# A change to a kernel

A Trainium2 kernel in raw Bass. Each change is traced through the code before it is run; then its result is given, and at the end why.

## The inputs

From the reference program:

~~~python
D_MODEL = 1024
BATCH = 1
SEQ = 256
DEPTH = 2
CTX_LEN = 256
GRID_W = 64
MLA_HEADS = 4
QK_NOPE = 64
QK_ROPE = 32
V_DIM = 64
Q_LORA = 256
KV_LORA = 128
ATTN_W = MLA_HEADS * V_DIM
Q_BLOCK = 128
ROPE_BASE = 10000.0
AXIS_DIM = QK_ROPE // 2
AXIS_FREQS = AXIS_DIM // 2
CONV_W = 256
CONV_K = 31
FOURIER_W = 256
FOURIER_GROUPS = 4
FOURIER_GDIM = FOURIER_W // FOURIER_GROUPS
SGU_W = 256
SGU_GROUPS = 4
SGU_GDIM = SGU_W // SGU_GROUPS
CHUNK = 128
MIX_W = ATTN_W + CONV_W + FOURIER_W + SGU_W
Q_OFF = 0
KV_OFF = Q_OFF + Q_LORA
ROPE_OFF = KV_OFF + KV_LORA
CONV_OFF = ROPE_OFF + QK_ROPE
FOUR_OFF = CONV_OFF + 2 * CONV_W
SGU_OFF = FOUR_OFF + FOURIER_W
GATE_OFF = SGU_OFF + 2 * SGU_W
IN_DIM = GATE_OFF + MIX_W
RMS_EPS = 1e-6
LN_EPS = 1e-5
N_MIX_HEADS = 16
HEAD_DIM = D_MODEL // N_MIX_HEADS
N_HEADS_DIL = 6
DILATED_PAIRS = ((128, 1), (512, 4), (2048, 16))
N_HEADS_DIFF = 4
DIFF_QK_DIM = HEAD_DIM // 2
N_HEADS_SB = 6
D_IN = sum(IN_SIZES)
D_FF = 2816
NORM_EPS = 1e-6
def setup_inputs(seed=0):
    out = dict(first_inputs(seed))
    for name, value in second_inputs(seed + 1).items():
        if name != "x":
            out[name + "_2"] = value
    return out
def setup_inputs(seed=0):
    import zlib
    import numpy as np
    out = dict(_drawn_inputs(seed))
    spreads = {}
    factors = {'ctx': 4.5,
     'b_ada': 3.865,
     'norm_g': 5.325,
     'q_norm_g': 8.0,
     'kv_norm_g': 8.0,
     'conv_b': 8.0,
     'conv_ln_g': 8.0,
     'conv_ln_b': 35.131,
     'b_pw': 25.939,
     'b_fourier': 23.341,
     'sgu_ln_g': 8.0,
     'sgu_ln_b': 8.0,
     'diff_subln_gain_2': 14.577}
    for name, (base, spread) in spreads.items():
        noise = np.random.default_rng([zlib.crc32(name.encode()), seed]).standard_normal(out[name].shape)
        drawn = base * np.exp(spread * noise) if base else spread * noise
        out[name] = __import__('jax').numpy.asarray(drawn.astype(out[name].dtype))
    for name, factor in factors.items():
        out[name] = (out[name] * factor).astype(out[name].dtype)
    return out
~~~

## The kernel

This version passes the check below. Parts that the changes do not touch are left out, as marked.

~~~python
from contextlib import ExitStack
import numpy as np
import concourse.bass as bass
from concourse import mybir
F32 = mybir.dt.float32
F32R = mybir.dt.float32r
ACT = mybir.ActivationFunctionType
ALU = mybir.AluOpType
AXX = mybir.AxisListType.X
P = 128
D = 1024
KD = D // P
T = 256
# ... lines 14 to 17 left out
NOPE = 64
ROPE = 32
QK = NOPE + ROPE
# ... lines 21 to 23 left out
FG_DIM = 64
# ... lines 25 to 30 left out
N_DIL, N_DIFF, N_SB = 6, 4, 6
# ... lines 32 to 37 left out
SPLIT = 6
class Marks:
# ... lines 40 to 42 left out
    def sem(self, stage):
        if stage not in self.sems:
            self.sems[stage] = self.ctx.enter_context(self.nc.semaphore(stage))
        return self.sems[stage]
    def done(self, stage, *key):
        s = self.sem(stage)
        self.counts[stage] = self.counts.get(stage, 0) + 1
        self.table[(stage,) + key] = self.counts[stage]
        return s, 1
    def at(self, stage, *key):
        return self.sem(stage), self.table.get((stage,) + key, 1)
def constants():
# ... lines 55 to 62 left out
    scale = 1.0 / np.sqrt(T * FG_DIM)
# ... lines 64 to 97 left out
def projection_banks():
    out = []
    for L in range(2):
# ... lines 101 to 103 left out
        out.append({(n if len(n) > 1 else n[0]): i % 4 for i, n in enumerate(names)})
    return out
PB = projection_banks()
ADA_AT = (slice(0, 2), slice(32, 34))
ADA_STEP = [range(3 * i // 2, 3 * (i + 1) // 2) for i in range(8)]
YB = [{(t, h): 2 * t + h for t in range(4) for h in range(2)}, {(t, h): 4 + 2 * t + h for t in range(2) for h in range(2)}]
# ... lines 110 to 117 stand in the diff
    ctx = ExitStack()
    with ctx:
        def sb(name, shape, scope=ctx, dt=F32):
            return scope.enter_context(nc.sbuf_tensor(name, shape, dt))
        M = Marks(nc, ctx, table)
        done, at = M.done, M.at
        ring = sb("weight_ring", [P, RING, 2048])
        X = sb("residual", [P, 2, D])
        KB = sb("const_base", [P, C_END])
        vec = sb("vectors", [P, 3, P])
        vT = sb("vectors_T", [P, 3, P])
        CS = sb("silu_c", [P, 16])
# ... lines 130 to 167 left out
        CG = carve(4 * SEGP).rearrange("p (j s n) -> p j s n", j=2, s=2)
# ... lines 169 to 172 left out
        U = carve(1024).rearrange("p (j n) -> p j n", j=2)
# ... lines 174 to 176 left out
        V = fT.rearrange("p j n -> p (j n)").rearrange("p (t n) -> p t n", t=4)
        Pm = [w.rearrange("p t n -> p (t n)").rearrange("p (b n) -> p b n", b=2) for w in (VN, sq[:, 0:2, :])]
        PT = [w.rearrange("p j n -> p (j n)").rearrange("p (k n) -> p k n", k=4) for w in (U, csg)]
# ... lines 180 to 187 stand in the diff
        HBL = sb("hidden_low", [P, 2, T], dt=F32R)
        hbuf = sb("hidden", [P, 2, T])
        sgate = sb("silu_gate", [P, 2, T])
        alibi = sb("alibi", [P, 10, 384])
        FQ = sb("qk_feature_major", [P, 16, T])
        FV = sb("v_token_major", [P, 2, D])
        ZE = sb("mixer_maps", [P, 6, 384])
# ... lines 195 to 201 stand in the diff
        dft_n = KB[:, C_DN:C_DN + 1024].rearrange("p (s t n) -> p s t n", s=2, t=2)
        full, gap = KB[:, C_FULL:C_FULL + 384], KB[:, C_GAP:C_GAP + 384]
        rcos, rsin = KB[NOPE:QK, C_ROPE:C_ROPE + T], KB[NOPE:QK, C_ROPE + T:C_ROPE + 2 * T]
        B = [ctx.enter_context(nc.psum_tensor(f"bank{i}", [P, 512], F32)) for i in range(8)]
        slot_loaded = [M.sem(f"slot{i}_loaded") for i in range(RING)]
        s_silu, s_h, s_hh, s_hl = (M.sem(n) for n in ("silu_ready", "hidden_ready", "hidden_high_ready", "hidden_low_ready"))
        s_high, s_low, s_used = (M.sem(n) for n in ("unit_high_ready", "unit_low_ready", "unit_used"))
# ... lines 209 to 222 left out
        for L in range(2):
# ... lines 224 to 229 left out
        SITES = [("ffn", 0), ("mix", 0), ("ffn", 1), ("ffn", 2), ("mix", 1), ("ffn", 3)]
        for kind, n in SITES:
# ... lines 232 to 238 left out
        UNITS2, unit_base = [], []
        for kind, n in SITES:
# ... lines 241 to 252 left out
        for L in range(2):
# ... lines 254 to 268 left out
        def step(v, j, per):
            return v if j is None else j * per + v
        def y_out(i, t, hf):
            return (s_used, unit_base[i + 1]) if (t, hf) == (1, 1) else at("y_ready", "site", i, t, hf)
        def unit_source(U):
            n, half, kind = UNITS2[U]
            return cols(n)[:, :, half * P:(half + 1) * P] if kind == "c" else rows(n)[:, half, :]
        def unit_in(W, U):
            w = W[:, U % SPLIT, :]
            return w.rearrange("p (k n) -> p k n", k=8) if UNITS2[U][2] == "c" else w
        def at_slot(m, j=None):
            sem, count = filled(m)
            return sem, step(count, j, 16)
        block = ctx.enter_context(nc.Block())
        @block.sync
        def _(sp):
            def fill(n, src, w):
                if n - RING in last_unit:
                    sp.wait_ge(s_low, last_unit[n - RING] + 1)
                elif n >= RING:
                    sp.wait_ge(*at(*LAST[n - RING]))
                if n in two_part:
                    for q in range(2):
                        sp.dma_start(cols(n)[:, :, q * P:(q + 1) * P], src[q]).then_inc(slot_loaded[n % RING], 16)
                    return
                dst = cols(n, w) if w else rows(n)
                sp.dma_start(dst, src).then_inc(slot_loaded[n % RING], 16)
# ... lines 296 to 302 left out
            def ffn(idx):
# ... lines 304 to 309 left out
                with sp.Fori(0, FFN_PAIRS - 1) as j:
                    for q, src in enumerate((g, u, d)):
                        n = b0 + 3 + q
                        sp.wait_ge(s_low, j * 6 + (last_unit[n - RING] + 1))
                        s = src[bass.ds(j + 1, 1)]
                        dst = cols(n) if q < 2 else rows(n)
                        sp.dma_start(dst, s.rearrange("i p a n -> p (i a) n")).then_inc(slot_loaded[n % RING], 16)
# ... lines 317 to 328 left out
        def _(pool):
# ... lines 330 to 347 left out
            def layer(L):
# ... lines 349 to 353 left out
                for j in range(2):
                    for half in range(2):
                        src = w_uq[:, j, :].rearrange("p (h n) -> p h n", h=4)[:, :, NOPE:QK].rearrange("p h (a x f) -> p h a x f", a=2, x=2)[:, :, :, 1 - half, :]
                        dst = w_uqs[:, j, :].rearrange("p (h a x f) -> p h a x f", h=4, a=2, x=2)[:, :, :, half, :]
# ... lines 358 to 361 left out
                for half in range(2):
                    src = cols(n, 160)[:, :, P:P + ROPE].rearrange("p k (a x f) -> p k a x f", a=2, x=2)[:, :, :, 1 - half, :]
                    dst = w_krs.rearrange("p k (a x f) -> p k a x f", a=2, x=2)[:, :, :, half, :]
# ... lines 365 to 397 left out
            pool.wait_ge(*at("conv_out", 1, 1))
            load(alibi[:, :, :].rearrange("p h n -> p (h n)"), I["k_alibi"], "alibi_loaded")
            for i, (kind, n) in enumerate(SITES):
                if kind == "mix":
                    pool.wait_ge(M.sem("base_loaded"), 48)
                    for h in range(N_SB):
                        pool.wait_ge(*at("softplus_ready", n, h))
                        pool.tensor_tensor(ZP[:, h, :], ZP[:, h, :], full, ALU.mult).then_inc(*done("softplus_masked", n, h))
# ... lines 406 to 413 left out
        def _(act):
# ... lines 415 to 424 left out
            def ada_copy(L, s):
                act.wait_ge(*at("ada_rows", L, s))
                A(ada_row[ADA_AT[s % 2], :], B[6][ADA_AT[s % 2], 0:T], ACT.Copy).then_inc(*done("ada_copied", L, s))
            def norm(site, tiles):
# ... lines 429 to 435 left out
                A(stat[:, 8:8 + len(tiles)], stat[:, 0:len(tiles)], ACT.Sqrt, bias=eps[:, 0:1], scale=1.0 / D).then_inc(*done("rms_ready", *site))
            def layer(L):
# ... lines 438 to 442 left out
                for c in range(0, KD, 2):
# ... lines 444 to 446 left out
                    A(hT[:, c, T:TT], B[c % 4][:, T:TT], ACT.Identity, scale=adag[:, c, 1:2], bias=ada[:, c, 1:2]).then_inc(*done("hT_ready_act", "b1", L, c))
# ... lines 448 to 454 left out
                for j in range(2):
# ... lines 456 to 460 left out
                    src = B[PB[L]["a", j]][:, 0:nq].rearrange("p (s n) -> p s n", n=T)
                    A(CG[:, j, 0:nq // T, PAD:PAD + T], src, ACT.Copy).then_inc(*done("a_ready", L, j))
                act.wait_ge(*at("q_square_sum", L))
                A(rq[:, 0, 0:nq], B[6][:, 0:nq], ACT.Sqrt, bias=eps[:, 2:3], scale=float(QK) / 256).then_inc(*done("q_root", L))
                act.wait_ge(*at("kv_square_sum", L))
                A(rq[:, 1, :], B[7][:, :], ACT.Sqrt, bias=eps[:, 0:1], scale=1.0 / 128).then_inc(*done("kv_root", L))
# ... lines 467 to 469 left out
                for j in range(2):
                    act.wait_ge(*at("proj", L, "f", j))
                    A(fT[:, j, 0:nq], B[PB[L]["f", j]][:, 0:nq], ACT.Copy).then_inc(*done("f_ready", L, j))
                for j in range(2):
                    act.wait_ge(*at("proj", L, "u", j))
                    A(U[:, j, 0:nq], B[PB[L]["u", j]][:, 0:nq], ACT.Copy).then_inc(*done("u_ready", L, j))
# ... lines 476 to 480 left out
                for v in range(nq // T):
                    for hf in range(2):
                        act.wait_ge(*at("gate_rows", L, v, hf))
                        A(GB[:, v, hf * 512:(hf + 1) * 512], B[(2 * v + hf) % 4][:, :], ACT.Copy).then_inc(*done("gate_row_ready", L, v, hf))
                for h in range(HEADS):
# ... lines 486 to 490 left out
                    A(csg[NOPE:QK, h // 2, (h % 2) * T:(h % 2 + 1) * T], B[h % 2][NOPE:QK, 0:T], ACT.Copy).then_inc(*done("q_copied", L, h))
                for h in range(HEADS):
                    act.wait_ge(*at("k_heads", L, h))
                    act.wait_ge(*at("fourier_tok", L, 1))
                    A(K[0:NOPE, h, :], B[h % 2][0:NOPE, :], ACT.Copy).then_inc(*done("k_copied", L, h))
# ... lines 496 to 501 left out
                def transposed(i):
                    seg, h, par = UNITS[i] + (i % 2,)
                    keys = TT if seg == 0 else T
                    for qt in range(2):
                        act.wait_ge(*at("p_T", L, seg, h, qt))
                        A(PT[par][:, 0:keys // P, qt * P:(qt + 1) * P], B[2 + qt][:, 0:keys].rearrange("p (k n) -> p k n", n=P), ACT.Copy).then_inc(*done("pT_ready", L, seg, h, qt))
# ... lines 508 to 518 left out
                    A(sq[:, j, 0:nq], cacc[:, j, 0:nq], ACT.Square).then_inc(*done("conv_square", L, j))
                act.wait_ge(*at("conv_var", L))
                A(rq[:, 0, 0:nq], B[1][:, 0:nq], ACT.Sqrt, bias=eps[:, 1:2], scale=1.0 / 256).then_inc(*done("conv_root", L))
# ... lines 522 to 540 stand in the diff
                        act.wait_ge(*at("final_scaled", t))
                    else:
                        for hf in range(2):
# ... lines 544 to 546 left out
                A(stat[:, 8:10], stat[:, 0:2], ACT.Sqrt, bias=eps[:, 0:1], scale=1.0 / D).then_inc(*done("rms_ready", "site", i))
# ... lines 548 to 554 left out
            def site_tail(i):
                for t in range(2):
# ... lines 557 to 560 left out
                    A(stat[:, 28 + t:29 + t], stat[:, 26 + t:27 + t], ACT.Sqrt, bias=eps[:, 0:1], scale=1.0 / D).then_inc(*done("y_root", i, t))
            def ffn(i, n):
                f0 = n * FFN_CHUNKS
                def silu(par, ready, free):
                    act.wait_ge(s_used, ready)
# ... lines 566 to 568 left out
                def hidden_high(par, ready, used, j=None):
                    act.wait_ge(s_h, ready)
                    if used is not None:
                        act.wait_ge(s_used, step(used + 1, j, 6))
                    A(HBH[:, par, :], hbuf[:, par, :], ACT.Copy).then_inc(s_hh, 1)
# ... lines 574 to 583 left out
                def pair(a, f, j=None):
# ... lines 585 to 588 left out
                    hidden_high(0, step(f + 1, j, 2), a - 1, j)
                    for U in split[1:3]:
                        high(U, j)
                    silu(1, step(a + 5, j, 6), step(f, j, 2))
                    for U in split[3:4]:
                        high(U, j)
                    hidden_high(1, step(f + 2, j, 2), a + 2, j)
                    for U in split[4:]:
                        high(U, j)
                with act.Fori(0, FFN_PAIRS - 2) as j:
                    pair(a + 5, f0 + 2, j)
# ... lines 600 to 622 stand in the diff
                for h in range(N_SB):
                    act.wait_ge(*at("z_ready", n, h))
                    A(ZE[:, h, :], B[h][:, 0:384], ACT.Abs).then_inc(*done("z_abs", n, h))
                for h in range(N_SB):
                    act.wait_ge(*at("z_abs", n, h))
                    A(ZE[:, h, :], ZE[:, h, :], ACT.Exp, scale=-1.0).then_inc(*done("z_exp", n, h))
                for h in range(N_SB):
                    act.wait_ge(*at("z_exp", n, h))
                    A(ZE[:, h, :], ZE[:, h, :], ACT.Ln, bias=1.0).then_inc(*done("z_ln", n, h))
                for h in range(N_SB):
                    act.wait_ge(*at("log_weight", n, h))
# ... lines 634 to 646 stand in the diff
                    high(unit_base[i + 1] + SPLIT - 1)
        @block.vector
        def _(dve):
            TS, STT, TTn, CP = dve.tensor_scalar, dve.scalar_tensor_tensor, dve.tensor_tensor, dve.tensor_copy
            dve.wait_ge(*at("vec_transposed"))
            CP(vT[:, :, :], B[0][:, 0:384].rearrange("p (b n) -> p b n", b=3)).then_inc(*done("vec_T", 0))
            def scale_rows(site, tiles):
# ... lines 654 to 656 left out
                for t in tiles:
                    TS(XN[:, t, :] if site[0] == "b1" else XN2[:, t, :], xt(t), stat[:, 12 + t:13 + t], None, ALU.mult).then_inc(*done("x_scaled", *site, t))
            def modulation(L):
# ... lines 660 to 662 left out
                STT(adag[:, :, :], ada[:, 8:16, :], 1.0, vT[:, L, R_NORM:R_NORM + 8].unsqueeze(2).to_broadcast([P, 8, 2]), ALU.add, ALU.mult).then_inc(*done("ada_ready", L))
            def layer(L):
# ... lines 665 to 670 left out
                for c in range(1, KD, 2):
                    dve.wait_ge(*at("x_T", "b1", L, c))
                    TS(hT[:, c, 0:T], B[c % 4][:, 0:T], adag[:, c, 0:1], ada[:, c, 0:1], ALU.mult, ALU.add)
                    TS(hT[:, c, T:TT], B[c % 4][:, T:TT], adag[:, c, 1:2], ada[:, c, 1:2], ALU.mult, ALU.add).then_inc(*done("hT_ready_dve", "b1", L, c))
                dve.wait_ge(*at("ws_transposed", L))
                CP(wsT, B[5][:, :].rearrange("p (g n) -> p g n", g=4)).then_inc(*done("wsT_ready", L))
                dve.wait_ge(*at("proj", L, "kr"))
                dve.wait_ge(M.sem("base_loaded"), 48)
                TTn(krot[NOPE:QK, 0:T], B[PB[L]["kr"]][NOPE:QK, 0:T], rcos, ALU.mult).then_inc(*done("kr_cos", L))
                CP(krot[NOPE:QK, T:TT], B[PB[L]["kr"]][NOPE:QK, T:TT]).then_inc(*done("kr_copied", L))
                dve.wait_ge(*at("proj", L, "krs"))
                TTn(ropet[NOPE:QK, 0:T], B[PB[L]["krs"]][NOPE:QK, 0:T], rsin, ALU.mult).then_inc(*done("kr_sin", L))
# ... lines 683 to 690 left out
                for j in range(2):
                    dve.wait_ge(*at("q_part_ready", L, j))
                    STT(qp[:, j, 0:nq], qp[:, j, 0:nq], vT[:, L, R_QN + j:R_QN + j + 1], rq[:, 0, 0:nq], ALU.mult, ALU.mult).then_inc(*done("q_latent", L, j))
                dve.wait_ge(*at("inverse", "kv", L))
                STT(kvp, kvp, vT[:, L, R_KVN:R_KVN + 1], rq[:, 1, :], ALU.mult, ALU.mult).then_inc(*done("kv_latent", L))
                for t in range(nt):
                    dve.wait_ge(*at("fourier_feat", L, t))
                    CP(FA[:, t, :, :], B[6 + t % 2][:, :].rearrange("p (j n) -> p j n", j=2)).then_inc(*done("fa_ready", L, t))
                for t in range(nt):
                    dve.wait_ge(*at("proj", L, "v", t))
                    dve.bn_stats(stat[:, 44:50], B[PB[L]["v", t]][:, 0:256]).then_inc(*done("v_bn", L, t))
                    CP(VN[:, t, :], B[PB[L]["v", t]][:, 0:256]).then_inc(*done("v_copied", L, t))
# ... lines 703 to 705 left out
                for m in range(2):
                    dve.wait_ge(*at("fourier_tok", L, m))
                    CP(cacc[:, m, 0:nq], B[6 + m][:, 0:nq]).then_inc(*done("f_mixed", L, m))
# ... lines 709 to 711 left out
                for t in range(nt):
                    dve.wait_ge(*at("v_copied", L, t))
                    TS(VN[:, t, :], VN[:, t, :], stat[:, 32 + 2 * t:33 + 2 * t], stat[:, 40 + t:41 + t], ALU.subtract, ALU.mult).then_inc(*done("v_normalised", L, t))
                for m in range(2):
                    dve.wait_ge(*at("fourier_out", L, m))
                    dve.wait_ge(*at("sg_ready", L, 4 + m))
                    STT(SG[:, 4 + m, 0:nq], B[4 + m][:, 0:nq], vT[:, L, R_BF + m:R_BF + m + 1], SG[:, 4 + m, 0:nq], ALU.add, ALU.mult).then_inc(*done("four_branch", L, m))
                for m in range(2):
                    dve.wait_ge(*at("sgu_mixed", L, m))
                    dve.wait_ge(*at("u_gated", L, m))
                    TTn(SG[:, 6 + m, 0:nq], B[6 + m][:, 0:nq], U[:, m, 0:nq], ALU.mult).then_inc(*done("sgu_branch", L, m))
# ... lines 723 to 731 left out
                for h in range(HEADS):
                    dve.wait_ge(*at("q_copied", L, h))
                    qc = csg[NOPE:QK, h // 2, (h % 2) * T:(h % 2 + 1) * T]
                    TTn(Q[NOPE:QK, h, 0:T], qc, rcos, ALU.mult).then_inc(*done("q_cos", L, h))
                    dve.wait_ge(*at("q_swapped", L, h))
                    TTn(ropet[NOPE:QK, (h % 2) * T:(h % 2 + 1) * T], B[2 + h % 2][NOPE:QK, 0:T], rsin, ALU.mult).then_inc(*done("q_sin", L, h))
# ... lines 738 to 740 left out
                for t in range(4):
                    dve.wait_ge(*at("v_heads", L, t))
                    CP(V[:, t, :], B[4 + t][:, 0:256]).then_inc(*done("v_heads_ready", L, t))
# ... lines 744 to 750 left out
                def row_scale(i):
# ... lines 752 to 757 left out
                    for qt in range(2):
                        TS(Pm[par][:, qt, 0:keys], Pm[par][:, qt, 0:keys], stat[:, 24 + 2 * par + qt:25 + 2 * par + qt], None, ALU.mult).then_inc(*done("p_ready", L, seg, h, qt))
                def gated_heads(i):
                    seg, h = UNITS[i]
                    if h % 2:
                        dve.wait_ge(*at("attn", L, seg, h))
                        sl = SG[:, h // 2, seg * T:(seg + 1) * T]
                        TTn(sl, B[4 + h // 2][:, 0:T], sl, ALU.mult).then_inc(*done("attn_ready", L, h, seg))
# ... lines 766 to 780 left out
                for j in range(2):
                    dve.wait_ge(*at("conv_tap", L, j, CONV_K - 1))
                    STT(cacc[:, j, 0:nq], B[0][:, 0:nq], -1.0 / 256, cacc[:, j, 0:nq], ALU.mult, ALU.add).then_inc(*done("conv_centred", L, j))
# ... lines 784 to 786 left out
                for j in range(2):
                    dve.wait_ge(*at("conv_square", L, j))
                    dve.wait_ge(*at("conv_centred", L, j))
                    TTn(cacc[:, j, 0:nq], cacc[:, j, 0:nq], rq[:, 0, 0:nq], ALU.mult).then_inc(*done("conv_normalised", L, j))
# ... lines 791 to 796 stand in the diff
                        dve.wait_ge(*at("gate_row_ready", L, t // 2, hf))
                        if t:
                            dve.wait_ge(*at("x_updated", "b1", L, t - 1, hf))
                        elif L:
                            dve.wait_ge(*at("x_updated", "b1", 0, 3, hf))
                        TTn(ytmp[:, hf, :], B[YB[L][t, hf]][:, :], GB[:, t // 2, hf * 512:(hf + 1) * 512], ALU.mult).then_inc(*done("out_scaled", "b1", L, t, hf))
            def conv_steps(L):
                nseg = 2 if L == 0 else 1
                for k in range(CONV_K):
                    for j in range(2):
                        accv = cacc[:, j, 0:nseg * T].rearrange("p (s n) -> p s n", n=T)
                        src = CG[:, j, 0:nseg, k:k + T]
                        w = vT[:, L, R_CW + 2 * k + j:R_CW + 2 * k + j + 1]
                        if k == 0:
                            dve.wait_ge(*at("glu_ready", L, j))
                            dve.wait_ge(*at("fourier_out", L, 1))
                            TS(accv, src, w, vT[:, L, R_CB + j:R_CB + j + 1], ALU.mult, ALU.add).then_inc(*done("conv_tap", L, j, k))
                        else:
                            dve.wait_ge(*at("conv_tap", L, j, k - 1))
                            STT(accv, src, w, accv, ALU.mult, ALU.add).then_inc(*done("conv_tap", L, j, k))
                    yield
            def low(U, j=None):
                dve.wait_ge(s_high, step(U + 1, j, 6))
                TTn(unit_in(WL, U), unit_source(U), unit_in(WH, U).bitcast(F32), ALU.subtract).then_inc(s_low, 1)
# ... lines 821 to 823 left out
            dve.reciprocal(stat[:, 12:14], stat[:, 8:10]).then_inc(*done("inverse", "final"))
            dve.wait_ge(*at("inverse", "final"))
# ... lines 826 to 833 stand in the diff
                    last = dve.tensor_tensor_reduce(out=S2[:, m, q * 32:q * 32 + 32], in0=lam_in[:, m, q * 64:q * 64 + 32], in1=lam_in[:, m, q * 64 + 32:q * 64 + 64], scale=1.0, scalar=0.0, op0=ALU.mult, op1=ALU.add, accum_out=lamv[:, m, q:q + 1])
                last.then_inc(*done("lambda_sums", m))
            for m in range(2):
# ... lines 837 to 839 left out
                TS(lamv[:, m, 5:6], vT[:, 2, R_SUB + m:R_SUB + m + 1], 1.0 - init, None, ALU.mult).then_inc(*done("sub_gain", m))
# ... lines 841 to 851 left out
            def site_tail(i):
                kind, n = SITES[i]
                for t in range(2):
# ... lines 855 to 859 left out
                    if kind == "ffn":
                        TS(stat[:, 30 + t:31 + t], stat[:, 28 + t:29 + t], 0.5, None, ALU.mult).then_inc(*done("y_scale", "half", i, t))
# ... lines 862 to 864 left out
                    for hf in range(2):
# ... lines 866 to 871 left out
                        STT(ytmp[:, hf, :], B[4 + 2 * t + hf][:, :], sc, gain_row[:, hf * 512:(hf + 1) * 512], ALU.mult, ALU.mult).then_inc(*done("out_scaled", "site", i, t, hf))
            def ffn(i, n):
                f0 = n * FFN_CHUNKS
                def product(par, ready):
                    dve.wait_ge(s_silu, ready)
                    TTn(hbuf[:, par, :], B[par][:, T:TT], sgate[:, par, :], ALU.mult).then_inc(s_h, 1)
# ... lines 878 to 890 left out
                def pair(a, f, j=None):
# ... lines 892 to 895 left out
                    hidden_low(0, step(f + 1, j, 2))
                    for U in split[1:3]:
                        low(U, j)
                    product(1, step(f + 2, j, 2))
                    for U in split[3:4]:
                        low(U, j)
                    hidden_low(1, step(f + 2, j, 2))
                    for U in split[4:]:
                        low(U, j)
                with dve.Fori(0, FFN_PAIRS - 2) as j:
                    pair(a + 5, f0 + 2, j)
# ... lines 907 to 925 stand in the diff
                def unit_bias(u):
                    hd = u if u < N_DIL else N_DIL + (u - N_DIL) // 2
                    dve.wait_ge(*at("scores2", n, u))
                    if u >= 2:
                        dve.wait_ge(*at("exp2_ready", n, u - 2))
                    for qt, (a, w) in enumerate(((0, P), (P, T))):
                        last = dve.tensor_tensor_reduce(out=S2[:, u % 2, a:a + w], in0=B[u % 2][:, a:a + w], in1=alibi[:, hd, a:a + w], scale=-1.0, scalar=-NEG, op0=ALU.add, op1=ALU.min, accum_out=stat[:, 16 + 2 * (u % 2) + qt:17 + 2 * (u % 2) + qt])
                    last.then_inc(*done("neg_max2", n, u))
                def unit_norm(u):
                    dve.wait_ge(*at("exp2_ready", n, u))
                    dve.reciprocal(stat[:, 54 + 2 * (u % 2):56 + 2 * (u % 2)], stat[:, 20 + 2 * (u % 2):22 + 2 * (u % 2)]).then_inc(*done("inverse2", n, u))
                    dve.wait_ge(*at("inverse2", n, u))
                    second = u >= N_DIL and (u - N_DIL) % 2
                    if second:
                        TS(stat[:, 58:60], stat[:, 54 + 2 * (u % 2):56 + 2 * (u % 2)], lamv[:, n, 4:5], None, ALU.mult).then_inc(*done("lambda_scaled", n, u))
                        dve.wait_ge(*at("lambda_scaled", n, u))
                        dve.wait_ge(*at("p2_ready", n, u - 1))
                        for qt, (a, w) in enumerate(((0, P), (P, T))):
                            last = STT(SS[:, u % 4, a:a + w], SS[:, u % 4, a:a + w], stat[:, 58 + qt:59 + qt], SS[:, (u - 1) % 4, a:a + w], ALU.mult, ALU.add)
                    else:
                        for qt, (a, w) in enumerate(((0, P), (P, T))):
                            last = TS(SS[:, u % 4, a:a + w], SS[:, u % 4, a:a + w], stat[:, 54 + 2 * (u % 2) + qt:55 + 2 * (u % 2) + qt], None, ALU.mult)
                    last.then_inc(*done("p2_ready", n, u))
                def split_out(b, src, stage):
                    CP(HH[:, b, :], src).then_inc(*done("o_part", n, "high", b))
                    dve.wait_ge(*at("o_part", n, "high", b))
                    TTn(HL[:, b, :], src, HH[:, b, :].bitcast(F32), ALU.subtract).then_inc(*done(stage, n, b))
# ... lines 953 to 972 stand in the diff
                    dve.wait_ge(*at("ob_inverse", n, b))
                    dve.wait_ge(*at("sub_gain", n))
                    STT(OB2[:, b, :], OB2[:, b, :], lamv[:, n, 5:6], sgate[:, b, :], ALU.mult, ALU.mult).then_inc(*done("o_part", n, "normed", b))
                    dve.wait_ge(*at("o_part", n, "normed", b))
                    split_out(3 + b, OB2[:, b, :], "o_ready")
# ... lines 978 to 983 left out
                for b in range(3):
                    dve.wait_ge(*at("attn3", n, 2 * b + 1))
                    split_out(5 + b, B[6 + b % 2][:, 0:T], "o_ready")
                for U in range(u0 + 24, u0 + 31):
# ... lines 988 to 993 stand in the diff
                    low(unit_base[i + 1] + SPLIT - 1)
        @block.tensor
        def _(pe):
            mm, tr = pe.matmul, pe.transpose
            readers = {b: [] for b in range(8)}
            def hand_over(b, *reads):
                old, readers[b] = readers[b], list(reads)
                return old
            pe.wait_ge(M.sem("vec_loaded"), 64)
            for r in hand_over(0, ("vec_T", 0)):
# ... lines 1004 to 1020 left out
            def ada_transpose(L, s):
# ... lines 1022 to 1027 left out
                for q in range(2):
                    blk = 2 * s + q
                    last = tr(B[7][:, 2 * blk:2 * blk + 2], ada_row[ADA_AT[s % 2], q * P:(q + 1) * P], ident[ADA_AT[s % 2], ADA_AT[s % 2]])
                last.then_inc(*done("ada_T", L, s))
            def layer(L):
# ... lines 1033 to 1255 left out
                for m in range(2):
# ... lines 1257 to 1262 left out
                    last.then_inc(*done("conv_out", L, m))
# ... lines 1264 to 1299 left out
            W, H, HB = (WH, WL), (HH, HL), (HBH, HBL)
            def feature_major(o, U):
                for k in range(KD):
                    last = three(o, lambda x: unit_in(W[x], U)[:, k, :], lambda y: H[y][:, k, :], k == 0, k == KD - 1)
                return last
            def ffn(i, n):
# ... lines 1306 to 1313 left out
                def gate_up(par, U, free, j=None):
                    if free is not None:
                        pe.wait_ge(s_h, free)
                    for q in range(2):
                        pe.wait_ge(s_low, step(U + q + 1, j, 6))
                        feature_major(B[par][:, q * T:(q + 1) * T], U + q).then_inc(s_used, 1)
                def down(par, U, ready, first, final, j=None):
                    pe.wait_ge(s_hl, ready)
                    pe.wait_ge(s_low, step(U + 1, j, 6))
# ... lines 1323 to 1327 left out
                    last.then_inc(s_used, 1)
# ... lines 1329 to 1332 left out
                def pair(a, f, j=None):
                    gate_up(0, a, step(f - 1, j, 2), j)
                    down(1, a + 2, step(f, j, 2), False, False, j)
                    gate_up(1, a + 3, step(f, j, 2), j)
                    down(0, a + 5, step(f + 1, j, 2), False, False, j)
                with pe.Fori(0, FFN_PAIRS - 2) as j:
                    pair(a + 5, f0 + 2, j)
                pair(a + 5 + 6 * (FFN_PAIRS - 2), f0 + FFN_CHUNKS - 2)
# ... lines 1341 to 1373 stand in the diff
                    mm(b[:, 0:P], FQ[p0:p0 + kk, qb, 0:P], FQ[p0:p0 + kk, kb, 0:P], start=True, stop=True)
                    mm(b[:, P:384], FQ[p0:p0 + kk, qb, P:T], FQ[p0:p0 + kk, kb, :], start=True, stop=True).then_inc(*done("scores2", n, u))
                def value(h, u):
                    for r in hand_over(2 + h % 2, ("pT2_ready", n, h)):
                        pe.wait_ge(*at(*r))
                    b = B[2 + h % 2]
                    pe.wait_ge(*at("p2_ready", n, u))
                    src = SS[:, u % 4, :]
                    tr(b[:, 0:P], src[:, 0:P], ident)
                    tr(b[:, P:T], src[:, P:T], ident)
                    tr(b[:, T:384], src[:, T:384], ident).then_inc(*done("p2_T", n, h))
# ... lines 1385 to 1411 stand in the diff
                    pe.wait_ge(*at("ob_square", n, b))
                    for r in hand_over(4 + b, ("ob_root", n, b)):
# ... lines 1414 to 1421 left out
                for h in range(N_SB):
# ... lines 1423 to 1427 left out
                    pe.wait_ge(*at("v2_ready", n, 5))
                    hv = N_DIL + N_DIFF + h
                    mm(o[:, 0:T], FV[:, 0, hv * 64:(hv + 1) * 64], ZP[:, h, 0:T], start=True, stop=False, skip_group_check=True)
                    mm(o[:, P:T], FV[:, 1, hv * 64:(hv + 1) * 64], ZP[:, h, T:384], start=False, stop=True, skip_group_check=True).then_inc(*done("attn3", n, h))
# ... lines 1432 to 1435 left out
                for k in range(KD):
                    U = u0 + 24 + k
                    pe.wait_ge(s_low, U + 1)
                    pe.wait_ge(*at("o_ready", n, k))
# ... lines 1440 to 1444 left out
                    last.then_inc(s_used, 1)
# ... lines 1446 to 1462 left out
    for L in range(2):
# ... lines 1464 to 1474 left out
        I = {n: nc.dram_tensor("in_" + n, v.shape, _mybir.dt.from_np(v.dtype), kind="ExternalInput").ap() for n, v in arrays.items()}
# ... lines 1476 to 1483 left out
~~~

## The check

Each version is built for the chip and then run in the instruction-level simulator with its race detector on. The run must end, and the outputs must be finite and agree with the reference within bounds. A version can fail by a data race, a semaphore race, a deadlock, NaN or inf, wrong values, a read of memory that it has not written, or a refusal by the build. The simulator fills memory that was never written with NaN and refuses most reads of bytes that still belong to an earlier tile.

## Change 1, to the kernel above

~~~diff
--- before.py
+++ after.py
@@ -110,8 +110,11 @@
 MIX_SLOTS = [((0, 1), "qk", (0, 1)), ((2, 3), "qk", (2, 3)), ((4, 5), "qk", (4, 5)), ((6, 7), "v", (0, 1)), ((8, 23), "v", (2, 7)),
              ((9, 10), "qk", (6, 7)), ((11, 12), "qk", (8, 9)), ((13, 14), "v", (3, 4)),
              ((15, 16), "qk", (10, 11)), ((17, 18), "qk", (12, 13)), ((19, 20), "qk", (14, 15)), ((21, 22), "v", (5, 6))]
-PROJ2 = [(kind, b) for _, kind, bs in MIX_SLOTS for b in (bs if kind == "qk" else bs[:1])]
-PB2 = {b: i % 4 for i, b in enumerate(PROJ2)}
+PROJ2 = []
+for s, (_, kind, blocks) in enumerate(MIX_SLOTS):
+    PROJ2 += [(2 * s, kind, blocks)] if kind == "v" else [(2 * s + q, kind, (b,)) for q, b in enumerate(blocks)]
+PROJ2_AHEAD = 8
+PB2 = {(kind, blocks[0]): 6 + i % 2 for i, (_, kind, blocks) in enumerate(PROJ2)}
 QKSC = [0.125] * 3 + [1.0] * 3 + [32 ** -0.5] * 2 + [1.0] * 2 + [0.125] * 3 + [1.0] * 3
 UNIT_HEAD = list(range(N_DIL)) + [h for d in range(N_DIFF) for h in (None, N_DIL + d)]
 def program(nc, I, out, table):
@@ -180,8 +183,6 @@
         ropet = gate_diag[:, 0, :]
         first.close()
         XN2 = sb("x_scaled_2", [P, 2, D])
-        WH = sb("weights_high", [P, SPLIT, 1024], dt=F32R)
-        WL = sb("weights_low", [P, SPLIT, 1024], dt=F32R)
         HH = sb("input_high", [P, KD, T], dt=F32R)
         HL = sb("input_low", [P, KD, T], dt=F32R)
         HBH = sb("hidden_high", [P, 2, T], dt=F32R)
@@ -195,7 +196,10 @@
         SS, S2 = ZE[:, 0:4, :], ZE[:, 4:6, :]
         PT2 = sb("weights_T", [P, 2, 384])
         ZP = sb("softplus", [P, 6, 384])
-        OB2 = sb("differential_out", [P, 2, T])
+        OB = sb("softmax_heads_out", [P, 5, T])
+        OB2 = OB[:, 3:5, :]
+        WH = sb("weights_high", [P, SPLIT, 1024], dt=F32R)
+        WL = sb("weights_low", [P, SPLIT, 1024], dt=F32R)
         ident, ones = KB[:, C_ID:C_ID + P], KB[:, C_ONES:C_ONES + P]
         heads2, ntri, negones = (KB[:, c:c + P] for c in (C_H2, C_NTRI, C_NONE))
         dft_d = KB[:, C_DD:C_DD + 256]
@@ -522,19 +526,22 @@
                 for j in range(2):
                     act.wait_ge(*at("conv_normalised", L, j))
                     A(csg[:, j, 0:nq], cacc[:, j, 0:nq], ACT.Silu, scale=vT[:, L, R_CLG + j:R_CLG + j + 1], bias=vT[:, L, R_CLB + j:R_CLB + j + 1]).then_inc(*done("conv_act", L, j))
+            def high(U, j=None):
+                act.wait_ge(*at_slot(UNITS2[U][0], j))
+                if U >= SPLIT:
+                    act.wait_ge(s_used, step(U - SPLIT + 1, j, 6))
+                A(unit_in(WH, U), unit_source(U), ACT.Copy).then_inc(s_high, 1)
             layer(0)
             layer(1)
+            act.wait_ge(*at("conv_out", 1, 1))
+            for unit in range(4):
+                high(unit)
             for t in range(2):
                 for hf in range(2):
                     act.wait_ge(*at("x_updated", "b1", 1, t, hf))
                 A(XN2[:, t, :], X[:, t, :], ACT.Square, accum_out=stat[:, t:t + 1]).then_inc(*done("final_squares", t))
             act.wait_ge(*at("final_squares", 1))
             A(stat[:, 8:10], stat[:, 0:2], ACT.Sqrt, bias=eps[:, 0:1], scale=1.0 / D).then_inc(*done("final_root"))
-            def high(U, j=None):
-                act.wait_ge(*at_slot(UNITS2[U][0], j))
-                if U >= SPLIT:
-                    act.wait_ge(s_used, step(U - SPLIT + 1, j, 6))
-                A(unit_in(WH, U), unit_source(U), ACT.Copy).then_inc(s_high, 1)
             def site_norm(i):
                 for t in range(2):
                     if i == 0:
@@ -600,23 +607,32 @@
                 pair(a + 5 + 6 * (FFN_PAIRS - 2), f0 + FFN_CHUNKS - 2)
             def mix(i, n):
                 u0 = unit_base[i]
-                for s, (_, kind, blocks) in enumerate(MIX_SLOTS):
-                    for q, b in enumerate(blocks):
-                        if kind == "qk" and b % 2 == 0:
-                            act.wait_ge(s_used, u0 + 2 * s + q + 1)
-                            A(FQ[:, b, :], B[PB2["qk", b]][:, 0:T], ACT.Copy, scale=QKSC[b]).then_inc(*done("qk_ready_act", n, b))
-                        high(u0 + 2 * s + q + SPLIT)
-                for u in range(N_DIL + 2 * N_DIFF):
+                def projected(unit, kind, blocks):
+                    b = blocks[0]
+                    if kind == "qk" and b % 2 == 0:
+                        act.wait_ge(s_used, u0 + unit + 1)
+                        A(FQ[:, b, :], B[PB2["qk", b]][:, 0:T], ACT.Copy, scale=QKSC[b]).then_inc(*done("qk_ready_act", n, b))
+                    for q in range(len(blocks)):
+                        high(u0 + unit + q + SPLIT)
+                def numerators(u):
                     act.wait_ge(*at("neg_max2", n, u))
                     for qt, (a, w) in enumerate(((0, P), (P, T))):
                         last = A(SS[:, u % 4, a:a + w], S2[:, u % 2, a:a + w], ACT.Exp, scale=-1.0, bias=stat[:, 16 + 2 * (u % 2) + qt:17 + 2 * (u % 2) + qt], accum_out=stat[:, 20 + 2 * (u % 2) + qt:21 + 2 * (u % 2) + qt])
                     last.then_inc(*done("exp2_ready", n, u))
-                    h = UNIT_HEAD[u]
-                    if h is not None:
-                        act.wait_ge(*at("p2_T", n, h))
-                        A(PT2[:, h % 2, :], B[2 + h % 2][:, 0:384], ACT.Copy).then_inc(*done("pT2_ready", n, h))
+                def transposed(h):
+                    act.wait_ge(*at("p2_T", n, h))
+                    A(PT2[:, h % 2, :], B[2 + h % 2][:, 0:384], ACT.Copy).then_inc(*done("pT2_ready", n, h))
+                for product in PROJ2[:PROJ2_AHEAD]:
+                    projected(*product)
+                for u in range(len(UNIT_HEAD) + 1):
+                    if u and UNIT_HEAD[u - 1] is not None:
+                        transposed(UNIT_HEAD[u - 1])
+                    if u < len(UNIT_HEAD):
+                        numerators(u)
+                    for product in PROJ2[PROJ2_AHEAD + u:PROJ2_AHEAD + u + 1]:
+                        projected(*product)
                 for b in range(2):
-                    act.wait_ge(*at("ob_ready", n, b))
+                    act.wait_ge(*at("ob_ready", n, 3 + b))
                     A(sgate[:, b, :], OB2[:, b, :], ACT.Square).then_inc(*done("ob_square", n, b))
                     act.wait_ge(*at("ob_sum", n, b))
                     A(sgate[:, b, :], B[4 + b][:, T:TT], ACT.Sqrt, bias=eps[:, 0:1]).then_inc(*done("ob_root", n, b))
@@ -634,13 +650,14 @@
                     A(ZP[:, h, :], ZE[:, h, :], ACT.Exp).then_inc(*done("weight_ready", n, h))
                 for U in range(u0 + 24, u0 + 31):
                     high(U + SPLIT)
-            for unit in range(SPLIT):
-                high(unit)
             for m in range(2):
                 act.wait_ge(*at("lambda_sums", m))
                 A(lamv[:, m, 2:4], lamv[:, m, 0:2], ACT.Exp).then_inc(*done("lambda_exp", m))
             for i, (kind, n) in enumerate(SITES):
                 site_norm(i)
+                if i == 0:
+                    high(4)
+                    high(5)
                 (ffn if kind == "ffn" else mix)(i, n)
                 site_tail(i)
                 if i < 5:
@@ -791,6 +808,9 @@
                 for m in range(2):
                     dve.wait_ge(*at("conv_out", L, m))
                     STT(SG[:, 2 + m, 0:nq], B[2 + m][:, 0:nq], vT[:, L, R_BPW + m:R_BPW + m + 1], SG[:, 2 + m, 0:nq], ALU.add, ALU.mult).then_inc(*done("conv_branch", L, m))
+                if L:
+                    for unit in range(4):
+                        low(unit)
                 for t in range(nt):
                     for hf in range(2):
                         dve.wait_ge(*at("y_ready", "b1", L, t, hf))
@@ -826,8 +846,6 @@
             dve.wait_ge(M.sem("final_loaded"), 16)
             for t in range(2):
                 STT(X[:, t, :], X[:, t, :], stat[:, 12 + t:13 + t], gain_row[:, :], ALU.mult, ALU.mult).then_inc(*done("final_scaled", t))
-            for unit in range(SPLIT):
-                low(unit)
             dve.wait_ge(M.sem("base_loaded"), 48)
             for m in range(2):
                 for q in range(2):
@@ -907,19 +925,22 @@
                 pair(a + 5 + 6 * (FFN_PAIRS - 2), f0 + FFN_CHUNKS - 2)
             def mix(i, n):
                 u0 = unit_base[i]
-                for s, (_, kind, blocks) in enumerate(MIX_SLOTS):
+                def projected(unit, kind, blocks):
+                    b = blocks[0]
                     if kind == "v":
-                        dve.wait_ge(s_used, u0 + 2 * s + 2)
-                        src = B[PB2["v", blocks[0]]][:, :].rearrange("p (t b n) -> p t b n", t=2, b=2)
-                        dst = FV[:, :, :].rearrange("p t (b n) -> p t b n", n=P)[:, :, blocks[0]:blocks[1] + 1:blocks[1] - blocks[0], :]
+                        dve.wait_ge(s_used, u0 + unit + 2)
+                        src = B[PB2["v", b]][:, :].rearrange("p (t b n) -> p t b n", t=2, b=2)
+                        dst = FV[:, :, :].rearrange("p t (b n) -> p t b n", n=P)[:, :, b:blocks[1] + 1:blocks[1] - b, :]
                         for t in range(2):
                             last = CP(dst[:, t], src[:, t])
-                        last.then_inc(*done("v2_ready", n, blocks[0]))
-                    for q, b in enumerate(blocks):
-                        if kind == "qk" and b % 2:
-                            dve.wait_ge(s_used, u0 + 2 * s + q + 1)
-                            TS(FQ[:, b, :], B[PB2["qk", b]][:, 0:T], QKSC[b], None, ALU.mult).then_inc(*done("qk_ready_dve", n, b))
-                        low(u0 + 2 * s + q + SPLIT)
+                        last.then_inc(*done("v2_ready", n, b))
+                    elif b % 2:
+                        dve.wait_ge(s_used, u0 + unit + 1)
+                        TS(FQ[:, b, :], B[PB2["qk", b]][:, 0:T], QKSC[b], None, ALU.mult).then_inc(*done("qk_ready_dve", n, b))
+                    for q in range(len(blocks)):
+                        low(u0 + unit + q + SPLIT)
+                for product in PROJ2[:PROJ2_AHEAD]:
+                    projected(*product)
                 if n == 0:
                     dve.wait_ge(M.sem("alibi_loaded"), 16)
                 dve.wait_ge(*at("lambda_ready", n))
@@ -953,20 +974,19 @@
                 def head_out(h):
                     b = h // 2
                     dve.wait_ge(*at("attn2", n, h))
-                    if b < 3:
-                        split_out(b, B[4 + b % 2][:, 0:T], "o_ready")
-                    else:
-                        CP(OB2[:, b - 3, :], B[4 + b % 2][:, 0:T]).then_inc(*done("ob_ready", n, b - 3))
-                NU = N_DIL + 2 * N_DIFF
-                unit_bias(0)
-                for u in range(NU):
-                    if u + 1 < NU:
-                        unit_bias(u + 1)
-                    unit_norm(u)
-                    h = UNIT_HEAD[u]
-                    if h is not None and h % 2 == 0 and h:
-                        head_out(h - 1)
-                head_out(N_DIL + N_DIFF - 1)
+                    CP(OB[:, b, :], B[4 + b % 2][:, 0:T]).then_inc(*done("ob_ready", n, b))
+                for u in range(len(UNIT_HEAD) + 1):
+                    if u:
+                        unit_norm(u - 1)
+                    if u < len(UNIT_HEAD):
+                        unit_bias(u)
+                    for product in PROJ2[PROJ2_AHEAD + u:PROJ2_AHEAD + u + 1]:
+                        projected(*product)
+                    if u and UNIT_HEAD[u - 1] is not None and UNIT_HEAD[u - 1] % 2:
+                        head_out(UNIT_HEAD[u - 1])
+                for b in range(3):
+                    dve.wait_ge(*at("ob_ready", n, b))
+                    split_out(b, OB[:, b, :], "o_ready")
                 for b in range(2):
                     dve.wait_ge(*at("ob_root", n, b))
                     dve.reciprocal(sgate[:, b, :], sgate[:, b, :]).then_inc(*done("ob_inverse", n, b))
@@ -988,6 +1008,9 @@
                     low(U + SPLIT)
             for i, (kind, n) in enumerate(SITES):
                 site_norm(i)
+                if i == 0:
+                    low(4)
+                    low(5)
                 (ffn if kind == "ffn" else mix)(i, n)
                 site_tail(i)
                 if i < 5:
@@ -1341,33 +1364,31 @@
                 down(1, a + 6 * FFN_PAIRS - 1, f0 + FFN_CHUNKS, False, True)
             def mix(i, n):
                 u0 = unit_base[i]
-                for s, (_, kind, blocks) in enumerate(MIX_SLOTS):
+                def product(unit, kind, blocks):
+                    U, b = u0 + unit, blocks[0]
                     if kind == "qk":
-                        for q, idx in enumerate(blocks):
-                            U = u0 + 2 * s + q
-                            for r in hand_over(PB2[kind, idx], ("qk_ready_act" if idx % 2 == 0 else "qk_ready_dve", n, idx)):
-                                pe.wait_ge(*at(*r))
-                            pe.wait_ge(s_low, U + 1)
-                            feature_major(B[PB2[kind, idx]][:, 0:T], U).then_inc(s_used, 1)
+                        for r in hand_over(PB2[kind, b], ("qk_ready_act" if b % 2 == 0 else "qk_ready_dve", n, b)):
+                            pe.wait_ge(*at(*r))
+                        pe.wait_ge(s_low, U + 1)
+                        feature_major(B[PB2[kind, b]][:, 0:T], U).then_inc(s_used, 1)
                     else:
-                        U = u0 + 2 * s
-                        for r in hand_over(PB2[kind, blocks[0]], ("v2_ready", n, blocks[0])):
+                        for r in hand_over(PB2[kind, b], ("v2_ready", n, b)):
                             pe.wait_ge(*at(*r))
                         pe.wait_ge(s_low, U + 2)
                         wide = [w[:, U % SPLIT:U % SPLIT + 2, :].rearrange("p u (k n) -> p k u n", k=8) for w in W]
                         for t in range(2):
-                            o = B[PB2[kind, blocks[0]]][:, t * T:(t + 1) * T].rearrange("p (u n) -> p u n", u=2)
+                            o = B[PB2[kind, b]][:, t * T:(t + 1) * T].rearrange("p (u n) -> p u n", u=2)
                             for k in range(KD):
                                 last = three(o, lambda x: H[x][:, k, t * P:(t + 1) * P], lambda y: wide[y][:, k], k == 0, k == KD - 1)
                         last.then_inc(s_used, 2)
-                for b in range(16):
-                    pe.wait_ge(*at("qk_ready_act" if b % 2 == 0 else "qk_ready_dve", n, b))
                 def score(u):
                     if u < N_DIL:
                         qb, kb, p0, kk = u // 2, 3 + u // 2, (u % 2) * 64, 64
                     else:
                         d = u - N_DIL
                         qb, kb, p0, kk = 6 + d // 4, 8 + d // 4, (d % 4) * 32, 32
+                    for b in (qb, kb):
+                        pe.wait_ge(*at("qk_ready_act" if b % 2 == 0 else "qk_ready_dve", n, b))
                     for r in hand_over(u % 2, ("neg_max2", n, u)):
                         pe.wait_ge(*at(*r))
                     b = B[u % 2]
@@ -1385,27 +1406,32 @@
                 def weighted(h):
                     blk = h // 2
                     if h % 2 == 0:
-                        for r in hand_over(4 + blk % 2, ("o_ready", n, blk) if blk < 3 else ("ob_ready", n, blk - 3)):
+                        for r in hand_over(4 + blk % 2, ("ob_ready", n, blk)):
                             pe.wait_ge(*at(*r))
                     o = B[4 + blk % 2][(h % 2) * 64:(h % 2 + 1) * 64, :]
                     pe.wait_ge(*at("pT2_ready", n, h))
-                    pe.wait_ge(*at("v2_ready", n, 3))
+                    pe.wait_ge(*at("v2_ready", n, 2 if h < N_DIL else 3))
                     mm(o[:, 0:T], FV[:, 0, h * 64:(h + 1) * 64], PT2[:, h % 2, 0:T], start=True, stop=False, skip_group_check=True)
                     mm(o[:, P:T], FV[:, 1, h * 64:(h + 1) * 64], PT2[:, h % 2, T:384], start=False, stop=True, skip_group_check=True).then_inc(*done("attn2", n, h))
-                NU = N_DIL + 2 * N_DIFF
-                score(0)
-                for u in range(NU):
-                    if u + 1 < NU:
-                        score(u + 1)
-                    h = UNIT_HEAD[u]
+                for step_product in PROJ2[:PROJ2_AHEAD]:
+                    product(*step_product)
+                for u in range(len(UNIT_HEAD) + 1):
+                    h = UNIT_HEAD[u - 1] if u else None
+                    if u < len(UNIT_HEAD):
+                        score(u)
                     if h is not None:
-                        value(h, u)
+                        value(h, u - 1)
+                    for step_product in PROJ2[PROJ2_AHEAD + u:PROJ2_AHEAD + u + 1]:
+                        product(*step_product)
+                    if h is not None:
                         weighted(h)
                 def z(h):
                     for r in hand_over(h, ("log_weight", n, h)):
                         pe.wait_ge(*at(*r))
                     b = B[h]
                     p0, qb, kb = (h % 2) * 64, 10 + h // 2, 13 + h // 2
+                    for blk in (qb, kb):
+                        pe.wait_ge(*at("qk_ready_act" if blk % 2 == 0 else "qk_ready_dve", n, blk))
                     mm(b[:, 0:T], FQ[p0:p0 + 64, kb, 0:P], FQ[p0:p0 + 64, qb, :], start=True, stop=False, skip_group_check=True)
                     mm(b[:, T:384], FQ[p0:p0 + 64, kb, P:T], FQ[p0:p0 + 64, qb, P:T], start=False, stop=False, skip_group_check=True).then_inc(*done("z_ready", n, h))
                 for b in range(2):
~~~

### Trace

1. The hunks, in order.
- `PROJ2` becomes 20 products `(unit, kind, blocks)`. `PROJ2_AHEAD = 8`. `PB2` moves the projection banks from 0–3 to 6 and 7.
- `WH` and `WL` (24576 bytes each per partition) move from after `XN2` to after the new `OB` (5 x 256 fp32). `OB2` becomes a view of `OB`.
- ACT: `high` is defined earlier; units 0–3 run after `conv_out 1,1`, and units 4 and 5 after `site_norm(0)`. `mix` interleaves `projected`, `numerators` and `transposed`. `ob_ready` is keyed `3 + b`.
- DVE: `low` 0–3 sits in layer 1, 4 and 5 after `site_norm(0)`. `mix` is interleaved; heads go to `OB`, and blocks 0–2 are split after the loop.
- PE: `product` is interleaved with `score`, `value` and `weighted`. Waits on `qk_ready` move into `score` and `z`.

2. Product table by hand. Products 0–5 are qk0–5 (units 0–5), 6 is v(0,1) at unit 6, 7 is v(2,7) at unit 8, 8–11 are qk6–9 (units 10–13), 12 is v(3,4) at unit 14, 13–18 are qk10–15 (units 16–21), 19 is v(5,6) at unit 22. That makes 24 units, matching `u0 + 24` for the out projection. Parity gives bank 6 to product 0, 7 to product 7, 6 to product 12, 7 to product 19. `UNIT_HEAD` has 14 entries, so the loop has 15 trips; products 8–19 run in trips 0–11, and none is dropped.

3. Does every operand exist when consumed? Units 0–5 use FQ blocks 0–5, finished ahead. Unit 6 needs blocks 6 and 8, products 8 and 10 in trips 0 and 2. Unit 10 needs 7 and 9, trips 1 and 3. `score` waits on both blocks. Heads 0–5 need V blocks 0–2: `v2_ready` 2 follows block 0 on the same DVE queue. Heads 6–9 need blocks 3 and 4, product 12 in trip 4, while head 6 is weighted in trip 8. `attn3` waits on `v2_ready` 5, the last product. The removed 16-block wait is replaced in `score` and `z`.

4. Can the three queues wait in a circle? Trip 0: PE `score(0)`, then product 8, which waits on `v2_ready` 0 (issued in the lead-in) and `s_low` u0+11 (lead-in lows reach u0+15). DVE does `unit_bias(0)`, ACT `numerators(0)`, then both wait on product 8. Trip 1: DVE `unit_norm(0)` before `unit_bias(1)`; PE `value(0)` gets `p2_ready` 0; ACT `transposed(0)` precedes `numerators(1)`, so `weighted(0)` gets `pT2_ready`.
Trip 8: DVE `unit_norm(7)` needs `p2_ready` 6, already made in trip 7; PE then runs `value(6, 7)`, product 16, `weighted(6)`. Trip 11: product 19 needs `s_low` u0+24, supplied by `low(u0+23)` at product 14. Trip 14: `unit_norm(13)`, `value(9)`, `transposed(9)`, `weighted(9)`, `head_out(9)`. No circle appears.

5. Weight slots. `high(U)` waits for `s_used` at U-5, and ACT issues units in ascending order. The lead-in ends with `high(u0+15)` waiting for u0+10, which product 7 supplies by incrementing 2. The last product gives `high(u0+29)`, and the later range begins at u0+30. `wide` needs a `U % 6` not straddling: u0 = 66 gives slots 0, 2, 2, 4. The second base is 66+32+132 = 230 if the ffn sites use 66 units each, giving 2, 4, 4, 0. Every pair is contiguous.

6. Do reused scratch buffers race? `numerators(4)` overwrites SS slot 0: ACT already waited `p2_T` 0 in trip 1. Slot 2 of unit 6 is read by the unit-7 STT, and ACT waits the `p2_T` of unit 7 before `numerators(10)`. `stat[20..]` for unit u is rewritten after `neg_max2` u, which follows the `inverse2` wait of u-1 on DVE. `S2` for u waits `exp2_ready` u-2. `PT2[h % 2]` is rewritten after `p2_T` h, and `value(h)` follows `weighted(h-1)` on PE, whose matmuls complete in order according to the Trainium skill's TensorE page.

7. Banks. Scores use 0 and 1, transposes 2 and 3, weighted 4 and 5, products 6 and 7. Head 4 reuses bank 4 and waits `ob_ready` 0, made in trip 2; heads 6 and 8 wait `ob_ready` 1 and 2. `ob_sum` on bank 4+b takes over from `ob_ready` 4 and 3. Does a product hit a site's bank 6 or 7 still being read? Those y reads feed the residual, whose update precedes this site's transposes and HH, so PE is behind them. The PSUM page's rule, guarding by bank, is met.

8. HH and HL are inputs of the projections, now still running during attention. Could `split_out` overwrite them? It runs after the DVE loop, and `projected` for product 19 waited `s_used` u0+24, so all projections are finished. The copy into `OB` is waited by `ob_ready` 0–2 before the split. ACT squares wait on keys 3 and 4, which are the heads behind `OB2`. This closes.

9. Early units. DVE `low(0..3)` waits on ACT, which waits on `conv_out 1,1` and on ring fills. DVE has issued its `conv_branch` by then, and layer 1's four y products have separate banks (`YB[1]` is 4–7), so PE can finish them even if a fill awaits a slot read by the out projection. Units 4 and 5 follow `site_norm(0)` on both queues, ahead of their first use in `ffn`.

10. Memory layout. In bytes from the start of `XN2`: HH 8192, alibi 32768–48128, FQ to 64512, ZE to 81920, ZP to 94208, OB to 99328, WH to 123904, WL to 148480. These reuse what `first.close()` freed. WH and WL are now written while layer 1's out projection still reads `SG` and the gate rows; alibi is loaded at a lower offset than before (81920). Conv and attention buffers are finished by `conv_out 1,1`, since it depends on their PE and DVE chain. Whether `SG` or `GB` lies under 32768–48128 or above 99328 depends on the omitted allocation lines; no printed line shows an overlap. Growth is 3072 bytes and the total cannot be formed.

11. Forecast. Every printed dependence of the interleaving closes, and no operand becomes illegal. The riskiest new access is ACT writing `WH` during the end of layer 1, guarded by `act.wait_ge(*at("conv_out", 1, 1))` and the move of `WH` and `WL` past `OB`. A data race through memory from `first` is the residual risk, followed by space. A pass is expected.

Verdict before the run: it passes the check (chance of passing: 66 in 100).

### Result

The version passed the check.

## Why change 1 passed

A near version failed with a data race:

~~~text
RaceCondition: Single-core race (core 0)
WRITE(input_high) without proper synchronization with prior op READ(input_high) which is PE instruction #2946, but this WRITE is only synchronized with PE instructions through #2935.
Prior Instruction I-6954 :  PE Matmult out=[dt.float32@bank7_set:[[512, 128], [1, 256]]] in=[dt.float32r@input_high_set+512:[[2048, 128], [1, 256]], dt.float32r@weights_low_set+256:[[6144, 128], [1, 128]]] start_tensor_calc=False stop_tensor_calc=False tile_size=(128, 128) tile_position=(0, 0) 
[cut]
~~~

From that version to this one:

~~~diff
--- before.py
+++ after.py
@@ -197,5 +197,6 @@
         PT2 = sb("weights_T", [P, 2, 384])
         ZP = sb("softplus", [P, 6, 384])
-        OB2 = sb("differential_out", [P, 2, T])
+        OB = sb("softmax_heads_out", [P, 5, T])
+        OB2 = OB[:, 3:5, :]
         WH = sb("weights_high", [P, SPLIT, 1024], dt=F32R)
         WL = sb("weights_low", [P, SPLIT, 1024], dt=F32R)
@@ -632,5 +633,5 @@
                         projected(*product)
                 for b in range(2):
-                    act.wait_ge(*at("ob_ready", n, b))
+                    act.wait_ge(*at("ob_ready", n, 3 + b))
                     A(sgate[:, b, :], OB2[:, b, :], ACT.Square).then_inc(*done("ob_square", n, b))
                     act.wait_ge(*at("ob_sum", n, b))
@@ -974,8 +975,5 @@
                     b = h // 2
                     dve.wait_ge(*at("attn2", n, h))
-                    if b < 3:
-                        split_out(b, B[4 + b % 2][:, 0:T], "o_ready")
-                    else:
-                        CP(OB2[:, b - 3, :], B[4 + b % 2][:, 0:T]).then_inc(*done("ob_ready", n, b - 3))
+                    CP(OB[:, b, :], B[4 + b % 2][:, 0:T]).then_inc(*done("ob_ready", n, b))
                 for u in range(len(UNIT_HEAD) + 1):
                     if u:
@@ -987,4 +985,7 @@
                     if u and UNIT_HEAD[u - 1] is not None and UNIT_HEAD[u - 1] % 2:
                         head_out(UNIT_HEAD[u - 1])
+                for b in range(3):
+                    dve.wait_ge(*at("ob_ready", n, b))
+                    split_out(b, OB[:, b, :], "o_ready")
                 for b in range(2):
                     dve.wait_ge(*at("ob_root", n, b))
@@ -1406,5 +1407,5 @@
                     blk = h // 2
                     if h % 2 == 0:
-                        for r in hand_over(4 + blk % 2, ("o_ready", n, blk) if blk < 3 else ("ob_ready", n, blk - 3)):
+                        for r in hand_over(4 + blk % 2, ("ob_ready", n, blk)):
                             pe.wait_ge(*at(*r))
                     o = B[4 + blk % 2][(h % 2) * 64:(h % 2 + 1) * 64, :]
~~~

The risky place is `HH`: it is the input of every projection, and `split_out` reuses it for head outputs. Projections now run through trip 11 of the head loop. This version keeps `HH` intact because `head_out` only does `CP(OB[:, b, :], B[4 + b % 2][:, 0:T])`, and `split_out(b, OB[:, b, :], "o_ready")` comes after the loop. By then DVE has passed `dve.wait_ge(s_used, u0 + unit + 2)` for the last product, unit 22, a "v" product that DVE itself waits for.

The near version called `split_out` inside `head_out`. The message's read is at `input_high` offset 512, feature block 2, into bank 7 from slot 0 of `weights_low`. With u0 = 66 that fits product 15 (unit 18, 84 % 6 = 0), issued in trip 7. The write is likely `split_out(2, ...)` for head 5 in trip 6. It is ordered only by `attn2`, likely PE #2935; two score matmuls and nine of `feature_major` lead to #2946. In trip 7 `UNIT_HEAD[6]` is None, so no `value` call orders the two. The deciding rule is the message's: a write must be ordered after prior reads.

On a chip. No chip run of this version is shown, and a pass in the simulator leaves that open.

The trace in hindsight. The forecast was right. Step 8 decided it: "It runs after the DVE loop, and `projected` for product 19 waited `s_used` u0+24". That is the protection the near version lacked. Recounted: 20 products, 12 of them in trips 0–11; `low(u0+23)` at product 14; value slots 0, 2, 2, 4 and 2, 4, 4, 0; 99328 for the end of `OB`; 3072 bytes of growth.

Steps 9 and 10 rested partly on left-out lines: slot fills, the reuse of memory freed by `first.close()`, and whether `SG` or `GB` is overlapped. The pass settles those doubts for the simulator and the build.

To carry over. When matmuls that read a buffer are spread into a later loop, check each write that reuses that buffer: it must wait for the last such matmul, not only for the result it copies.
